# A transformer block: gated convolution, latent attention, feed-forward, gated output, final norm

A Trainium2 kernel in Tile, and a series of changes to it. Each change is traced through the code, then its result is given.

The kernel runs one transformer block on 1024 tokens, with features on the 128 partitions and tokens along the free dimension. Each fp32 operand of `gemm` is split into a rounded high part and a remainder, and `gemm` accumulates three matmuls per product in PSUM; most weights pass through `load_unit` into two-slot `whi` and `wlo` tags. Most norm statistics are summed over partitions by a ones matrix in `rbc`, whose parts are queued with `defer` on a code-side clock that `tick` advances, so they are emitted between other matmuls. PE runs its instructions in code order, while the other engines are reordered as tracked reads and writes of tiles allow. Pools open and close on the left and right sides of SBUF from phase to phase: convolution branch, attention, feed-forward, gate and final norm.

## The inputs

The reference program's inputs, by name, type and shape:

~~~text
x: float32 [1, 1024, 1024]
p: float32 [1, 1, 1024, 256]
norm_mix_g: float32 [1, 1024]
w_in: float32 [1, 1024, 1952]
conv_w: float32 [1, 3, 512]
q_norm_g: float32 [1, 256]
w_uq: float32 [1, 256, 768]
kv_norm_g: float32 [1, 128]
w_ukv: float32 [1, 128, 1024]
w_o: float32 [1, 1024, 1024]
norm_ffn_g: float32 [1, 1024]
w_up: float32 [1, 1024, 5632]
ffn_conv_w: float32 [1, 3, 5632]
ffn_conv_b: float32 [1, 5632]
w_down: float32 [1, 2816, 1024]
ple_norm_g: float32 [1, 1024]
w_ple_gate: float32 [1, 1024, 1024]
w_ple_proj: float32 [1, 256, 1024]
final_norm_g: float32 [1024]
~~~

## The kernel

This version passes the check below.

~~~python
from contextlib import ExitStack
import concourse.bass as bass
import concourse.tile as tile
from concourse import mybir
from concourse._compat import with_exitstack
F32 = mybir.dt.float32
FR = mybir.dt.float32r
I32 = mybir.dt.int32
AF = mybir.ActivationFunctionType
ALU = mybir.AluOpType
AX = mybir.AxisListType
P = 128
S = 1024
D = 1024
H = 8
NC_ = D // P
NFF = 22
EPS = 1e-6
SCALE = 96.0 ** -0.5
GROUPS = [4, 4, 4, 4, 3, 3]
V_MIX, V_FFN, V_PLE, V_FIN, V_Q, V_KV, V_CW, V_FW, V_FB = 0, 8, 16, 24, 32, 34, 35, 47, 179
NV = 223
U_CONV, U_OC, U_OM, U_UP, U_GATE, U_PROJ = 0, 12, 16, 20, 64, 72
@with_exitstack
def tile_block(ctx, tc, xT, pT, wlat, wun, wdn, wuq, wukv, vecs, cst, out):
    nc = tc.nc
    mm = nc.tensor.matmul
    act = nc.scalar.activation
    tt = nc.vector.tensor_tensor
    ptt = nc.gpsimd.tensor_tensor
    stt = nc.vector.scalar_tensor_tensor
    ctx.enter_context(tc.manual_schedule(engines={mybir.EngineType.PE}))
    def pool(name, side, bufs=1):
        st = ExitStack()
        p = st.enter_context(tc.tile_pool(name=name, bufs=bufs, side=side, reuse_waits="tile"))
        return p, st.close
    const, const_done = pool("const", "left")
    wp, wp_done = pool("wp", "left", 2)
    tmp, tmp_done = pool("tmp", "left", 4)
    ps = ctx.enter_context(tc.tile_pool(name="ps", bufs=2, space=bass.MemoryType.PSUM))
    dram = ctx.enter_context(tc.tile_pool(name="dram", bufs=1, space=bass.MemoryType.DRAM))
    f = lambda t: t.bitcast(F32)
    HALF = [slice(0, 512), slice(512, 1024)]
    tpool = [tmp]
    def ft(dt=F32, shape=None):
        return tpool[0].tile(shape or [P, S], dt, name="tmp")
    def big():
        return ps.tile([P, S], F32, name="big")
    def small():
        return ps.tile([P, 512], F32, name="small", bufs=4)
    def halves(p):
        return [p[:, s] for s in HALF]
    def pieces(acc):
        if isinstance(acc, list):
            return [(acc[i], HALF[i]) for i in range(2)]
        return [(acc, slice(0, S))]
    clock = [0.0]
    later = []
    def defer(us, fn):
        later.append((clock[0] + us, len(later), fn))
    def tick(us):
        clock[0] += us
        while True:
            due = [x for x in later if x[0] <= clock[0]]
            if not due:
                return
            x = min(due)
            later.remove(x)
            x[2]()
    def flush():
        while later:
            x = min(later)
            later.remove(x)
            x[2]()
    vec = const.tile([P, NV], F32, name="vec")
    nc.scalar.dma_start(out=vec, in_=vecs)
    ident = const.tile([P, P], F32, name="ident")
    ones = const.tile([P, 1], F32, name="ones")
    nc.vector.memset(ones, 1.0)
    eps = const.tile([P, 1], F32, name="eps")
    nc.vector.memset(eps, EPS)
    onesr = const.tile([P, P], FR, name="onesr")
    nc.vector.memset(f(onesr), 1.0)
    def vc(i):
        return vec[:, i:i + 1]
    def load_raw(src, n=1024, eng=None):
        raw = wp.tile([P, n], F32, name="wraw", bufs=3)
        (eng or nc.sync).dma_start(out=raw, in_=src)
        return raw
    def load_unit(src, n=1024):
        raw = load_raw(src, n)
        wh = wp.tile([P, n], FR, name="whi")
        wl = wp.tile([P, n], FR, name="wlo")
        act(out=wh, in_=raw, func=AF.Copy)
        ptt(out=wl, in0=raw, in1=f(wh), op=ALU.subtract)
        return wh, wl
    def gemm(acc, wh, wl, xh, xl, first, last, sl=HALF):
        hv = acc if isinstance(acc, list) else halves(acc)
        for p, s in zip(hv, sl):
            mm(p, wh, xh[:, s], start=first, stop=False)
        for p, s in zip(hv, sl):
            mm(p, wh, xl[:, s], start=False, stop=False)
        for p, s in zip(hv, sl):
            mm(p, wl, xh[:, s], start=False, stop=last)
        tick(0.00127 * sum(x.stop - x.start for x in sl))
    def blocks(acc, w, base, xh, xl, ks, n):
        for k in ks:
            c = slice((base + k) * P, (base + k) * P + P)
            gemm(acc, w[0][:, c], w[1][:, c], xh[k], xl[k], k == 0, k == n - 1)
    def unit_gemm(u, xh, xl, acc=None):
        w = load_unit(wun[u])
        acc = acc or big()
        blocks(acc, w, 0, xh, xl, range(8), 8)
        return acc
    def rsqrt(y, v, t, square):
        ts = nc.vector.tensor_scalar
        yi = y.bitcast(I32)
        ts(out=yi, in0=v.bitcast(I32), scalar1=1, scalar2=None, op0=ALU.logical_shift_right)
        ts(out=yi, in0=yi, scalar1=-1.0, scalar2=float(0x5F3759DF), op0=ALU.mult, op1=ALU.add)
        for _ in range(3):
            if square is None:
                stt(out=t, in0=y, scalar=-0.5, in1=y, op0=ALU.mult, op1=ALU.mult)
                tt(out=t, in0=t, in1=v, op=ALU.mult)
            else:
                square(out=t, in_=y, func=AF.Square)
                stt(out=t, in0=t, scalar=-0.5, in1=v, op0=ALU.mult, op1=ALU.mult)
            stt(out=y, in0=t, scalar=1.5, in1=y, op0=ALU.add, op1=ALU.mult)
    def rbc(ss, dim, r, wait, then, gap=0.5):
        n = ss.shape[1]
        sh = ft(FR)[:, 0:n]
        sl = ft(FR)[:, 0:n]
        nc.vector.tensor_copy(out=sh, in_=ss)
        tt(out=sl, in0=ss, in1=f(sh), op=ALU.subtract)
        q = ft()[:, 0:n]
        parts = [slice(c, min(c + 512, n)) for c in range(0, n, 512)]
        def part(i):
            s = parts[i]
            p = small()[:, 0:s.stop - s.start]
            mm(p, onesr, sh[:, s], start=True, stop=False)
            mm(p, onesr, sl[:, s], start=False, stop=True)
            act(out=ss[:, s], in_=p, func=AF.Identity, scale=1.0 / dim, bias=eps)
            rsqrt(r[:, s], ss[:, s], q[:, s], act)
            if i + 1 < len(parts):
                defer(gap, lambda: part(i + 1))
            else:
                then(r)
        defer(wait, lambda: part(0))
    def rbc_last(ss, dim, then):
        n = ss.shape[1] // P
        p8 = small()
        for t in range(n):
            mm(p8[:, t:t + 1], ss[:, t * P:t * P + P], ones, start=True, stop=True)
        v, y, t = [const.tile([P, n], F32, name=m) for m in ("rv", "ry", "rt")]
        nc.vector.tensor_scalar(out=v, in0=p8[:, 0:n], scalar1=1.0 / dim, scalar2=EPS, op0=ALU.mult, op1=ALU.add)
        rsqrt(y, v, t, None)
        p = small()[:, 0:n * P]
        for t in range(n):
            mm(p[:, t * P:t * P + P], y[:, t:t + 1].to_broadcast([P, P]), ident, start=True, stop=True)
        then(p)
    def conv3(src, w, bias):
        t = ft()
        if bias is None:
            act(out=t, in_=src, func=AF.Copy, scale=vc(w + 1))
        else:
            act(out=t, in_=src, func=AF.Identity, scale=vc(w + 1), bias=vc(bias))
        stt(out=t[:, 1:S], in0=src[:, 0:S - 1], scalar=vc(w), in1=t[:, 1:S], op0=ALU.mult, op1=ALU.add)
        stt(out=t[:, 0:S - 1], in0=src[:, 1:S], scalar=vc(w + 2), in1=t[:, 0:S - 1], op0=ALU.mult, op1=ALU.add)
        return t
    def split(src, hi, lo, eng=None):
        nc.scalar.copy(out=hi, in_=src)
        (eng or nc.gpsimd).tensor_tensor(out=lo, in0=src, in1=f(hi), op=ALU.subtract)
    def split_gain(x, g, hi, lo):
        act(out=hi, in_=x, func=AF.Copy, scale=g)
        stt(out=lo, in0=x, scalar=g, in1=f(hi), op0=ALU.mult, op1=ALU.subtract)
    def square_acc(ss, x, first, eng=None):
        if first:
            act(out=ss, in_=x, func=AF.Square)
        else:
            q = ft()[:, 0:x.shape[1]]
            act(out=q, in_=x, func=AF.Square)
            (eng or nc.gpsimd).tensor_tensor(out=ss, in0=ss, in1=q, op=ALU.add)
    def times(out_, acc, b):
        for p, s in pieces(acc):
            tt(out=out_[:, s], in0=p, in1=b[:, s], op=ALU.mult)
    latp, lat_done = pool("latp", "left")
    hp, h_done = pool("hp", "right")
    rawp, raw_done = pool("rawp", "right")
    qh = [latp.tile([P, S], FR, name=f"qh{i}") for i in range(2)]
    ql = [latp.tile([P, S], FR, name=f"ql{i}") for i in range(2)]
    kvh = latp.tile([P, S], FR, name="kvh")
    kvl = latp.tile([P, S], FR, name="kvl")
    T = latp.tile([P, S], F32, name="ropet")
    kth = [latp.tile([P, S], FR, name=f"kth{i}") for i in range(3)]
    ktl = [latp.tile([P, S], FR, name=f"ktl{i}") for i in range(3)]
    hh = [hp.tile([P, S], FR, name=f"hh{c}") for c in range(NC_)]
    hl = [hp.tile([P, S], FR, name=f"hl{c}") for c in range(NC_)]
    ss = rawp.tile([P, S], F32, name="ss")
    pq = [big(), big()]
    pkv = [small(), small()]
    pkr = [small(), small()]
    for c in range(NC_):
        raw = load_raw(wlat[c], 448)
        x = ft()
        if c == 0:
            for s in HALF:
                nc.sync.dma_start(out=x[:, s], in_=xT[c][:, s])
        else:
            nc.sync.dma_start(out=x, in_=xT[c])
        if c == 1:
            nc.sync.dma_start(out=ident, in_=cst[:, S:S + P])
        wh = wp.tile([P, 512], FR, name="whi")
        wl = wp.tile([P, 384], FR, name="wlo")
        nc.vector.tensor_copy(out=wh[:, 0:384], in_=raw[:, 0:384])
        nc.vector.tensor_copy(out=wh[:, 448:512], in_=raw[:, 384:448])
        for s in (HALF if c == 0 else [slice(0, S)]):
            split_gain(x[:, s], vc(V_MIX + c), hh[c][:, s], hl[c][:, s])
        tt(out=wl, in0=raw[:, 0:384], in1=f(wh)[:, 0:384], op=ALU.subtract)
        tt(out=wh[:, 384:448], in0=raw[:, 384:448], in1=f(wh)[:, 448:512], op=ALU.subtract)
        square_acc(ss, x, c == 0)
        a, z = c == 0, c == NC_ - 1
        gemm(pq[0], wh[:, 0:128], wl[:, 0:128], hh[c], hl[c], a, z)
        gemm(pq[1], wh[:, 128:256], wl[:, 128:256], hh[c], hl[c], a, z)
        gemm(pkv, wh[:, 256:384], wl[:, 256:384], hh[c], hl[c], a, z)
        for h in range(2):
            mm(pkr[h], wh[:, 384:512], hh[c][:, HALF[h]], start=a, stop=False)
        for h in range(2):
            mm(pkr[h], wh[:, 384:512], hl[c][:, HALF[h]], start=False, stop=z)
        tick(0.87)
    nc.sync.dma_start(out=T, in_=cst[:, 0:S])
    rawq = [rawp.tile([P, S], F32, name=f"rawq{i}") for i in range(2)]
    rawkv = rawp.tile([P, S], F32, name="rawkv")
    rawkr = rawp.tile([P, S], F32, name="rawkr")
    nc.vector.tensor_copy(out=rawq[0], in_=pq[0])
    nc.scalar.copy(out=rawq[1], in_=pq[1])
    krt = ft()
    for h in range(2):
        s = HALF[h]
        nc.scalar.copy(out=rawkv[:, s], in_=pkv[h])
        nc.scalar.copy(out=krt[64:128, s], in_=pkr[h][0:64])
        tt(out=rawkr[64:128, s], in0=pkr[h][64:128], in1=krt[64:128, s], op=ALU.add)
    def lat_norm(rows, dim, g, his, los):
        ssx = ft()
        for i, t in enumerate(rows):
            square_acc(ssx, t, i == 0)
        def then(r):
            for i, t in enumerate(rows):
                stt(out=t, in0=t, scalar=vc(g + i), in1=r, op0=ALU.mult, op1=ALU.mult)
                split(t, his[i], los[i])
        rbc(ssx, dim, rawp.tile([P, S], F32, name="rbc"), 9.0, then)
    r1 = [None]
    def lat_q():
        for t in rawq:
            ptt(out=t, in0=t, in1=r1[0], op=ALU.mult)
        lat_norm(rawq, 256, V_Q, qh, ql)
    def lat_kv():
        ptt(out=rawkv, in0=rawkv, in1=r1[0], op=ALU.mult)
        lat_norm([rawkv], 128, V_KV, [kvh], [kvl])
    def k_split(b, r, c, src):
        act(out=kth[b][r, c], in_=src, func=AF.Copy, scale=SCALE)
        stt(out=ktl[b][r, c], in0=src, scalar=SCALE, in1=f(kth[b])[r, c], op0=ALU.mult, op1=ALU.subtract)
    def lat_kr():
        tt(out=rawkr[64:128], in0=rawkr[64:128], in1=r1[0][64:128], op=ALU.mult)
        tt(out=rawkr[64:128], in0=rawkr[64:128], in1=T[64:128], op=ALU.mult)
        sw = ft()
        nc.scalar.copy(out=sw[64:96], in_=rawkr[96:128])
        nc.scalar.copy(out=sw[96:128], in_=rawkr[64:96])
        tt(out=sw[64:128], in0=sw[64:128], in1=rawkr[64:128], op=ALU.add)
        k_split(0, slice(64, 128), slice(0, S), sw[64:128])
        for i in range(1, 3):
            nc.vector.tensor_copy(out=kth[i][64:128], in_=f(kth[0])[64:128])
            nc.vector.tensor_copy(out=ktl[i][64:128], in_=f(ktl[0])[64:128])
    def set_r1(r):
        r1[0] = r
        defer(12, lat_q)
        defer(36, lat_kr)
        defer(44, lat_kv)
    rbc(ss, D, hp.tile([P, S], F32, name="rbc"), 6.0, set_r1)
    ycp, yc_done = pool("ycp", "left")
    yh, yl = [], []
    for b in range(4):
        pc = unit_gemm(U_CONV + 3 * b, hh, hl)
        t0 = ft()
        times(t0, pc, r1[0])
        pg = unit_gemm(U_CONV + 3 * b + 1, hh, hl)
        ptt(out=t0, in0=t0, in1=r1[0], op=ALU.mult)
        tt(out=t0, in0=pg, in1=t0, op=ALU.mult)
        t1 = conv3(t0, V_CW + 3 * b, None)
        ptt(out=t1, in0=t1, in1=r1[0], op=ALU.mult)
        pb = unit_gemm(U_CONV + 3 * b + 2, hh, hl)
        tt(out=t1, in0=pb, in1=t1, op=ALU.mult)
        a = ycp.tile([P, S], FR, name=f"ych{b}")
        z = ycp.tile([P, S], FR, name=f"ycl{b}")
        split(t1, a, z)
        yh.append(a)
        yl.append(z)
    flush()
    raw_done()
    h_done()
    yp, y_done = pool("yp", "right")
    atp, at_done = pool("atp", "right")
    YH = [yp.tile([P, S], FR, name=f"ymh{i}") for i in range(4)]
    YL = [yp.tile([P, S], FR, name=f"yml{i}") for i in range(4)]
    V = [atp.tile([P, H, P], FR, name=f"v{k}") for k in range(8)]
    kwh = atp.tile([P, 512], FR, name="kwh")
    kwl = atp.tile([P, 512], FR, name="kwl")
    raw = load_raw(wukv)
    vwh = wp.tile([P, 512], FR, name="whi")
    vwl = wp.tile([P, 512], FR, name="wlo")
    nc.scalar.copy(out=vwh, in_=raw[:, 512:1024])
    ptt(out=vwl, in0=raw[:, 512:1024], in1=f(vwh), op=ALU.subtract)
    nc.scalar.copy(out=kwh, in_=raw[:, 0:512])
    ptt(out=kwl, in0=raw[:, 0:512], in1=f(kwh), op=ALU.subtract)
    def v_chunk(k):
        c = slice(k * P, k * P + P)
        p = small()
        mm(p, kvh[:, c], vwh, start=True, stop=False)
        mm(p, kvh[:, c], vwl, start=False, stop=False)
        mm(p, kvl[:, c], vwh, start=False, stop=True)
        p3 = p.rearrange("p (h v) -> p h v", v=64)
        nc.scalar.copy(out=V[k][:, :, 0:64], in_=p3)
        tt(out=V[k][:, :, 64:128], in0=p3, in1=f(V[k])[:, :, 0:64], op=ALU.subtract)
        tick(0.65)
    def k_pair(h, n):
        p = small()
        c = slice(h * 64, h * 64 + P)
        gemm([p], kwh[:, c], kwl[:, c], kvh, kvl, True, True, [HALF[n]])
        for i in range(2):
            k_split((h + i) % 3, slice(0, 64), HALF[n], p[i * 64:i * 64 + 64])
    uq = [None]
    def q_head(h, n):
        if h % 2 == 0 and n == 0:
            uq[0] = load_unit(wuq[h // 2], 512)
        if n == 0:
            qT[h] = [atp.tile([P, S], FR, name=m, bufs=2) for m in ("qth", "qtl")]
        p = small()
        s = HALF[n]
        wh, wl = uq[0]
        for k in range(2):
            c = slice(k * 256 + (h % 2) * P, k * 256 + (h % 2) * P + P)
            gemm([p], wh[:, c], wl[:, c], qh[k], ql[k], k == 0, k == 1, [s])
        q = ft()[:, 0:512]
        tt(out=q, in0=p, in1=T[:, s], op=ALU.mult)
        split(q, qT[h][0][:, s], qT[h][1][:, s])
    qT = {}
    x1d = dram.tile([NC_, P, S], F32, name="x1d")
    for k in range(4):
        v_chunk(k)
    for d in range(NC_):
        if d % 2 == 0:
            w = load_unit(wun[U_OC + d // 2])
        x = ft()
        nc.sync.dma_start(out=x, in_=xT[d])
        p = big()
        blocks(p, w, d % 2 * 4, yh, yl, range(4), 4)
        tt(out=x, in0=p, in1=x, op=ALU.add)
        nc.sync.dma_start(out=x1d[d], in_=x)
        if d < 4:
            v_chunk(4 + d)
        if d in (3, 4):
            k_pair(0, d - 3)
        if d in (5, 6):
            q_head(0, d - 5)
    yc_done()
    ptp, pt_done = pool("ptp", "left", 2)
    E_ = {}
    PT = {}
    def scores(i):
        h = i // 8
        c = slice(i % 8 * P, i % 8 * P + P)
        qa, qz = qT[h]
        ka, kz = kth[h % 3], ktl[h % 3]
        p = big()
        for s in HALF:
            mm(p[:, s], qa[:, c], ka[:, s], start=True, stop=False)
        for s in HALF:
            mm(p[:, s], qa[:, c], kz[:, s], start=False, stop=False)
        for s in HALF:
            mm(p[:, s], qz[:, c], ka[:, s], start=False, stop=True)
        m = const.tile([P, 1], F32, name="mx", bufs=4)
        su = const.tile([P, 1], F32, name="sm", bufs=4)
        nc.vector.tensor_reduce(m, p, AX.X, ALU.max, negate=True)
        e = ft()
        act(out=e, in_=p, func=AF.Exp, bias=m, accum_out=su)
        nc.vector.reciprocal(out=su, in_=su)
        if i % 8 in (0, 2, 3, 5, 6):
            act(out=e, in_=e, func=AF.Copy, scale=su)
        else:
            nc.vector.tensor_scalar(out=e, in0=e, scalar1=su, scalar2=None, op0=ALU.mult)
        E_[i] = e
        tick(1.3)
    def transposes(i):
        if i % 2 == 0:
            PT[i // 2] = (ptp.tile([P, 8, 256], FR, name="pth"), ptp.tile([P, 8, 256], FR, name="ptl"))
        pth, ptl = PT[i // 2]
        e = E_.pop(i)
        qs = slice(i % 2 * P, i % 2 * P + P)
        for g in range(2):
            t = small().rearrange("p (k q) -> p k q", q=P)
            for k in range(4):
                nc.tensor.transpose(t[:, k, :], e[:, (g * 4 + k) * P:(g * 4 + k) * P + P], ident)
            ks = slice(g * 4, g * 4 + 4)
            nc.scalar.copy(out=pth[:, ks, qs], in_=t)
            tt(out=ptl[:, ks, qs], in0=t, in1=f(pth)[:, ks, qs], op=ALU.subtract)
        tick(0.87)
    def values(j):
        h = j // 4
        pth, ptl = PT.pop(j)
        o = small()[:, 0:256]
        for k in range(8):
            if k < 7:
                mm(o, V[k][:, h, :], pth[:, k, :], start=k == 0, stop=False)
            mm(o[0:64], V[k][:, h, 0:64], ptl[:, k, :], start=False, stop=False)
        mm(o, V[7][:, h, :], pth[:, 7, :], start=False, stop=True)
        b = slice(h % 2 * 64, h % 2 * 64 + 64)
        c = slice(j % 4 * 256, j % 4 * 256 + 256)
        y = yp.tile([P, 256], F32, name="yt", bufs=3)
        nc.scalar.copy(out=y[b], in_=o[64:128])
        tt(out=y[b], in0=o[0:64], in1=y[b], op=ALU.add)
        nc.vector.tensor_copy(out=YH[h // 2][b, c], in_=y[b])
        ptt(out=YL[h // 2][b, c], in0=y[b], in1=f(YH[h // 2])[b, c], op=ALU.subtract)
        tick(1.75)
    NT = 8 * H
    scores(0)
    scores(1)
    for i in range(NT):
        h = i // 8
        if i + 2 < NT:
            scores(i + 2)
        transposes(i)
        if i % 2 == 0 and i >= 2:
            values(i // 2 - 1)
        if i % 8 in (0, 1) and h % 2 == 1 and h < H - 1:
            k_pair(h + 1, i % 8)
        if i % 8 in (2, 4) and h < H - 1:
            q_head(h + 1, i % 8 // 2 - 1)
    at_done()
    pt_done()
    lat_done()
    xp, x_done = pool("xp", "left")
    x1 = [xp.tile([P, S], F32, name=f"x{c}") for c in range(NC_)]
    for d in range(NC_):
        nc.sync.dma_start(out=x1[d], in_=x1d[d])
    accs = {}
    ws = {}
    def out_mla(d, ks):
        if d % 2 == 0 and ks[0] == 0:
            ws[d // 2] = load_unit(wun[U_OM + d // 2])
        if d not in accs:
            accs[d] = [small(), small()] if d == 2 else big()
        blocks(accs[d], ws[d // 2], d % 2 * 4, YH, YL, ks, 4)
    out_mla(0, [0, 1, 2])
    out_mla(1, [0, 1, 2])
    values(NT // 2 - 1)
    out_mla(2, [0, 1, 2])
    ss = xp.tile([P, S], F32, name="ss")
    hh = [xp.tile([P, S], FR, name=f"hh{c}") for c in range(NC_)]
    hl = [xp.tile([P, S], FR, name=f"hl{c}") for c in range(NC_)]
    for d in range(NC_):
        out_mla(d, [3] if d < 3 else [0, 1, 2, 3])
        for p, s in pieces(accs[d]):
            tt(out=x1[d][:, s], in0=p, in1=x1[d][:, s], op=ALU.add)
        split_gain(x1[d], vc(V_FFN + d), hh[d], hl[d])
        square_acc(ss, x1[d], d == 0)
    y_done()
    gp, g_done = pool("gp", "right", 6)
    tmpb, tmpb_done = pool("tmpb", "right", 4)
    tpools = [tmp, tmpb]
    cnt = [0]
    r2 = [None]
    pend = []
    def ff_evac(c, j, acc, ab):
        a = ft()
        times(a, acc, r2[0])
        ab.append(conv3(a, V_FW + 3 * (2 * c + j), V_FB + 2 * c + j))
        if j == 0:
            act(out=ab[0], in_=ab[0], func=AF.Silu)
        else:
            g, u = ab
            tt(out=g, in0=g, in1=u, op=ALU.mult)
            a = gp.tile([P, S], FR, name="guh")
            z = gp.tile([P, S], FR, name="gul")
            split(g, a, z)
            done[c] = (a, z)
    def ff_chunk(c):
        ab = []
        tpool[0] = tmpb if c % 2 else tmp
        for j in range(2):
            acc = unit_gemm(U_UP + 2 * c + j, hh, hl, [small(), small()] if c == 1 and j == 0 else None)
            if r2[0] is None:
                pend.append((c, j, acc, ab))
            else:
                ff_evac(c, j, acc, ab)
    def set_r2(r):
        r2[0] = r
        while pend:
            ff_evac(*pend.pop(0))
    ph, wj = [], []
    def prep(src, lst):
        raw = load_raw(src)
        pair = (gp.tile([P, S], FR, name="guh"), gp.tile([P, S], FR, name="gul"))
        split(raw, *pair, nc.vector)
        lst.append(pair)
    done = {}
    rbc(ss, D, xp.tile([P, S], F32, name="rbc"), 9.0, set_r2)
    nxt = 0
    col = 0
    c0 = 0
    for g, n in enumerate(GROUPS):
        last = g == len(GROUPS) - 1
        ahead = c0 + n + 1 if g < len(GROUPS) - 2 else NFF
        while nxt < ahead:
            ff_chunk(nxt)
            nxt += 1
        for d in range(NC_):
            if last and d in (0, 1, 3):
                prep(*[(pT[0], ph), (pT[1], ph), None, (wun[U_PROJ], wj)][d])
            if d % 2 == 0:
                w = load_unit(wdn[:, col:col + 2 * n * P], 2 * n * P)
                col += 2 * n * P
            p = big()
            blocks(p, w, d % 2 * n, [done[c0 + k][0] for k in range(n)], [done[c0 + k][1] for k in range(n)], range(n), n)
            tt(out=x1[d], in0=p, in1=x1[d], op=ALU.add)
            if last:
                if d == 0:
                    ss = xp.tile([P, S], F32, name="ss")
                    hh, hl = [], []
                hh.append(xp.tile([P, S], FR, name=f"hh{d}"))
                hl.append(xp.tile([P, S], FR, name=f"hl{d}"))
                split_gain(x1[d], vc(V_PLE + d), hh[d], hl[d])
                square_acc(ss, x1[d], d == 0)
        c0 += n
    prep(wun[U_PROJ + 1], wj)
    r3 = [None]
    gate_pend = []
    PARTS = [(0, 512), (512, 768), (768, 1024)]
    sf = [xp.tile([P, b - a], F32, name=f"sf{i}") for i, (a, b) in enumerate(PARTS)]
    def gate_evac(i, d, pg, pj):
        a, b = PARTS[i]
        s = slice(a, b)
        g = ft()[:, 0:b - a]
        tt(out=g, in0=pg, in1=r3[0][:, s], op=ALU.mult)
        act(out=g, in_=g, func=AF.Sigmoid)
        tt(out=g, in0=pj, in1=g, op=ALU.mult)
        tt(out=x1[d][:, s], in0=x1[d][:, s], in1=g, op=ALU.add)
        square_acc(sf[i], x1[d][:, s], d == 0, nc.vector)
    def set_r3(r):
        r3[0] = r
        while gate_pend:
            gate_evac(*gate_pend.pop(0))
    def final(i):
        a, b = PARTS[i]
        def run(r):
            def put(d):
                o = x1[d][:, a:b]
                stt(out=o, in0=o, scalar=vc(V_FIN + d), in1=r, op0=ALU.mult, op1=ALU.mult)
                (nc.scalar if b == S and d % 2 else nc.sync).dma_start(out=out[d][:, a:b], in_=o)
            for d in range(NC_):
                if b == S:
                    put(d)
                else:
                    defer(1.0 + 2.2 * d, lambda d=d: put(d))
        return run
    rbc(ss, D, xp.tile([P, S], F32, name="rbc"), 8.0, set_r3)
    for i, (a, b) in enumerate(PARTS):
        s = slice(a, b)
        for d in range(NC_):
            w = load_unit(wun[U_GATE + d])
            if i == 0 and d in (2, 3):
                pg, pj = small(), small()
            else:
                p = big()
                pg, pj = p[:, 0:b - a], p[:, 512:512 + b - a]
            for k in range(2):
                c = slice((d % 4 * 2 + k) * P, (d % 4 * 2 + k) * P + P)
                gemm([pj], wj[d // 4][0][:, c], wj[d // 4][1][:, c], ph[k][0], ph[k][1], k == 0, k == 1, [s])
            for k in range(NC_):
                c = slice(k * P, k * P + P)
                gemm([pg], w[0][:, c], w[1][:, c], hh[k], hl[k], k == 0, k == NC_ - 1, [s])
            if r3[0] is None:
                gate_pend.append((i, d, pg, pj))
            else:
                gate_evac(i, d, pg, pj)
        if b < S:
            rbc(sf[i], D, xp.tile([P, b - a], F32, name="rf"), 5.0, final(i))
        else:
            rbc_last(sf[i], D, final(i))
    flush()
    tmpb_done()
    g_done()
    x_done()
    tmp_done()
    wp_done()
    const_done()
def _constants():
    import numpy as np
    dim = 32
    pos = np.arange(S, dtype=np.float32)
    inv = (np.float32(10000.0) ** (-np.arange(0, dim, 2, dtype=np.float32) / np.float32(dim))).astype(np.float32)
    ang = pos[None, :] * inv[:, None]
    cos, sin = np.cos(ang), np.sin(ang)
    c = np.zeros((P, S + P), np.float32)
    c[0:64, 0:S] = 1.0
    c[64:80, 0:S] = cos
    c[80:96, 0:S] = cos
    c[96:112, 0:S] = -sin
    c[112:128, 0:S] = sin
    c[:, S:] = np.eye(P, dtype=np.float32)
    return c
def kernel(**inputs):
    import numpy as np
    import concourse.bacc as bacc
    from concourse.bass_utils import run_bass_kernel_spmd
    a = {k: np.asarray(v) for k, v in inputs.items()}
    cat = np.concatenate
    def chunks(w):
        return w.reshape(-1, P, w.shape[1])
    def unit(w):
        return np.ascontiguousarray(chunks(w).transpose(1, 0, 2)).reshape(P, -1)
    def units_dk(w, per):
        k, n = w.shape[0] // P, w.shape[1] // P
        t = w.reshape(k, P, n // per, per, P).transpose(2, 1, 3, 0, 4)
        return [t[i].reshape(P, -1) for i in range(n // per)]
    w_in, w_o, w_up, w_dn = a["w_in"][0], a["w_o"][0], a["w_up"][0], a["w_down"][0]
    us = []
    for b in range(4):
        for o in (0, 1024, 512):
            us.append(unit(w_in[:, o + b * P:o + b * P + P]))
    us += units_dk(w_o[0:512], 2)
    us += units_dk(w_o[512:1024], 2)
    for c in range(NFF):
        for o in (0, NFF * P):
            us.append(unit(w_up[:, o + c * P:o + c * P + P]))
    dn = []
    c0 = 0
    for n in GROUPS:
        dn += units_dk(w_dn[c0 * P:(c0 + n) * P], 2)
        c0 += n
    for d in range(NC_):
        us.append(unit(a["w_ple_gate"][0][:, d * P:d * P + P]))
    us += units_dk(a["w_ple_proj"][0], 4)
    def swap(w):
        return cat([w[..., 16:32], w[..., 0:16]], -1)
    kr = w_in[:, 1920:1952]
    wlat = cat([w_in[:, 1536:1952], swap(kr)], 1).reshape(NC_, P, 448)
    uq = a["w_uq"][0].reshape(2, P, H, 96)
    uq = cat([uq, swap(uq[..., 64:96])], -1)
    uq = uq.reshape(2, P, 4, 256).transpose(2, 1, 0, 3).reshape(4, P, 512)
    ukv = a["w_ukv"][0].reshape(P, H, 2, 64).transpose(0, 2, 1, 3).reshape(P, 1024)
    def col(v):
        return v.reshape(-1, P).T
    def convw(w):
        n = w.shape[1] // P
        return w.reshape(3, n, P).transpose(2, 1, 0)
    fw = convw(a["ffn_conv_w"][0]).reshape(P, 2, NFF, 3).transpose(0, 2, 1, 3).reshape(P, -1)
    fb = col(a["ffn_conv_b"][0]).reshape(P, 2, NFF).transpose(0, 2, 1).reshape(P, -1)
    vecs = cat([col(a["norm_mix_g"][0]), col(a["norm_ffn_g"][0]), col(a["ple_norm_g"][0]),
                col(a["final_norm_g"]), col(a["q_norm_g"][0]), col(a["kv_norm_g"][0]),
                convw(a["conv_w"][0]).reshape(P, -1), fw, fb], 1)
    arrs = {
        "xT": a["x"][0].T.reshape(NC_, P, S),
        "pT": a["p"][0, 0].T.reshape(2, P, S),
        "wlat": wlat,
        "wun": np.stack(us),
        "wdn": cat(dn, 1),
        "wuq": uq,
        "wukv": ukv,
        "vecs": vecs,
        "cst": _constants(),
    }
    nc = bacc.Bacc("TRN2", target_bir_lowering=False, num_devices=1, dynamic_dma_scratch_size=1024)
    arrays, args = {}, []
    for k, v in arrs.items():
        v = np.ascontiguousarray(v)
        assert v.dtype == np.float32
        arrays[f"in_{k}_dram"] = v
        args.append(nc.dram_tensor(f"in_{k}_dram", v.shape, F32, kind="ExternalInput").ap())
    args.append(nc.dram_tensor("out_0_dram", (NC_, P, S), F32, kind="ExternalOutput").ap())
    with tile.TileContext(nc, schedule_with_timeline_sim=True) as tc:
        tile_block(tc, *args)
    r = run_bass_kernel_spmd(nc, [arrays], core_ids=[0])
    o = r.results[0]["out_0_dram"]
    return np.ascontiguousarray(o.reshape(D, S).T).reshape(1, S, D)
~~~

## The check

Each version is built for the chip and then run in the instruction-level simulator with its race detector on. The run must end, and the outputs must be finite and agree with the reference within bounds. A version can fail by a data race (a PSUM bank conflict among them), a semaphore race, a deadlock, NaN or inf, wrong values, a read of memory that it has not written, or a refusal by the build. The simulator fills memory that was never written with NaN and refuses most reads of bytes that still belong to an earlier tile. Tile gives a tile its slot at its first write; tiles of one tag take their slots in the order in which the code first writes them, while other ready work may be reordered; a deadlock over slots is found when the kernel is built.

## Change 1, to the kernel above

This one passes the check and is taken as given; some later changes start from it.

~~~diff
--- before.py
+++ after.py
@@ -118,17 +118,13 @@
         ts(out=yi, in0=v.bitcast(I32), scalar1=1, scalar2=None, op0=ALU.logical_shift_right)
         ts(out=yi, in0=yi, scalar1=-1.0, scalar2=float(0x5F3759DF), op0=ALU.mult, op1=ALU.add)
         for _ in range(3):
-            if square is None:
-                stt(out=t, in0=y, scalar=-0.5, in1=y, op0=ALU.mult, op1=ALU.mult)
-                tt(out=t, in0=t, in1=v, op=ALU.mult)
-            else:
-                square(out=t, in_=y, func=AF.Square)
-                stt(out=t, in0=t, scalar=-0.5, in1=v, op0=ALU.mult, op1=ALU.mult)
+            act(out=t, in_=y, func=AF.Square)
+            stt(out=t, in0=t, scalar=-0.5, in1=v, op0=ALU.mult, op1=ALU.mult)
             stt(out=y, in0=t, scalar=1.5, in1=y, op0=ALU.add, op1=ALU.mult)
-    def rbc(ss, dim, r, wait, then, gap=0.5):
+    def rbc(ss, dim, r, wait, then, gap=0.5, sh=None, sl=None):
         n = ss.shape[1]
-        sh = ft(FR)[:, 0:n]
-        sl = ft(FR)[:, 0:n]
+        sh = sh or ft(FR)[:, 0:n]
+        sl = sl or ft(FR)[:, 0:n]
         nc.vector.tensor_copy(out=sh, in_=ss)
         tt(out=sl, in0=ss, in1=f(sh), op=ALU.subtract)
         q = ft()[:, 0:n]
~~~

## Change 2, on top of change 1

~~~diff
--- before.py
+++ after.py
@@ -112,7 +112,7 @@
         acc = acc or big()
         blocks(acc, w, 0, xh, xl, range(8), 8)
         return acc
-    def rsqrt(y, v, t, square):
+    def rsqrt(y, v, t):
         ts = nc.vector.tensor_scalar
         yi = y.bitcast(I32)
         ts(out=yi, in0=v.bitcast(I32), scalar1=1, scalar2=None, op0=ALU.logical_shift_right)
@@ -135,7 +135,7 @@
             mm(p, onesr, sh[:, s], start=True, stop=False)
             mm(p, onesr, sl[:, s], start=False, stop=True)
             act(out=ss[:, s], in_=p, func=AF.Identity, scale=1.0 / dim, bias=eps)
-            rsqrt(r[:, s], ss[:, s], q[:, s], act)
+            rsqrt(r[:, s], ss[:, s], q[:, s])
             if i + 1 < len(parts):
                 defer(gap, lambda: part(i + 1))
             else:
@@ -148,7 +148,11 @@
             mm(p8[:, t:t + 1], ss[:, t * P:t * P + P], ones, start=True, stop=True)
         v, y, t = [const.tile([P, n], F32, name=m) for m in ("rv", "ry", "rt")]
         nc.vector.tensor_scalar(out=v, in0=p8[:, 0:n], scalar1=1.0 / dim, scalar2=EPS, op0=ALU.mult, op1=ALU.add)
-        rsqrt(y, v, t, None)
+        act(out=t, in_=v, func=AF.Sqrt)
+        nc.vector.reciprocal(out=y, in_=t)
+        stt(out=t, in0=y, scalar=-0.5, in1=y, op0=ALU.mult, op1=ALU.mult)
+        tt(out=t, in0=t, in1=v, op=ALU.mult)
+        stt(out=y, in0=t, scalar=1.5, in1=y, op0=ALU.add, op1=ALU.mult)
         p = small()[:, 0:n * P]
         for t in range(n):
             mm(p[:, t * P:t * P + P], y[:, t:t + 1].to_broadcast([P, P]), ident, start=True, stop=True)
@@ -235,14 +239,14 @@
         nc.scalar.copy(out=krt[64:128, s], in_=pkr[h][0:64])
         tt(out=rawkr[64:128, s], in0=pkr[h][64:128], in1=krt[64:128, s], op=ALU.add)
     def lat_norm(rows, dim, g, his, los):
-        ssx = ft()
         for i, t in enumerate(rows):
-            square_acc(ssx, t, i == 0)
+            square_acc(ss, t, i == 0)
         def then(r):
             for i, t in enumerate(rows):
                 stt(out=t, in0=t, scalar=vc(g + i), in1=r, op0=ALU.mult, op1=ALU.mult)
                 split(t, his[i], los[i])
-        rbc(ssx, dim, rawp.tile([P, S], F32, name="rbc"), 9.0, then)
+        r = rawp.tile([P, S], F32, name="rbc")
+        defer(14.0, lambda: rbc(ss, dim, r, 6.0, then, sh=kth[1], sl=kth[2]))
     r1 = [None]
     def lat_q():
         for t in rawq:
@@ -267,9 +271,9 @@
             nc.vector.tensor_copy(out=ktl[i][64:128], in_=f(ktl[0])[64:128])
     def set_r1(r):
         r1[0] = r
-        defer(12, lat_q)
-        defer(36, lat_kr)
-        defer(44, lat_kv)
+        defer(10, lat_q)
+        defer(42, lat_kv)
+        defer(80, lat_kr)
     rbc(ss, D, hp.tile([P, S], F32, name="rbc"), 6.0, set_r1)
     ycp, yc_done = pool("ycp", "left")
     yh, yl = [], []
@@ -300,8 +304,8 @@
     kwh = atp.tile([P, 512], FR, name="kwh")
     kwl = atp.tile([P, 512], FR, name="kwl")
     raw = load_raw(wukv)
-    vwh = wp.tile([P, 512], FR, name="whi")
-    vwl = wp.tile([P, 512], FR, name="wlo")
+    vwh = atp.tile([P, 512], FR, name="vwh")
+    vwl = atp.tile([P, 512], FR, name="vwl")
     nc.scalar.copy(out=vwh, in_=raw[:, 512:1024])
     ptt(out=vwl, in0=raw[:, 512:1024], in1=f(vwh), op=ALU.subtract)
     nc.scalar.copy(out=kwh, in_=raw[:, 0:512])
@@ -339,23 +343,31 @@
         split(q, qT[h][0][:, s], qT[h][1][:, s])
     qT = {}
     x1d = dram.tile([NC_, P, S], F32, name="x1d")
-    for k in range(4):
+    oc = {}
+    ow = {}
+    def out_conv(d, ks):
+        if d % 2 == 0 and ks[0] == 0:
+            ow[d // 2] = load_unit(wun[U_OC + d // 2])
+        if d not in oc:
+            oc[d] = big()
+        blocks(oc[d], ow[d // 2], d % 2 * 4, yh, yl, ks, 4)
+        if ks[-1] == 3:
+            x = ft()
+            nc.sync.dma_start(out=x, in_=xT[d])
+            tt(out=x, in0=oc[d], in1=x, op=ALU.add)
+            nc.sync.dma_start(out=x1d[d], in_=x)
+    out_conv(0, [0, 1, 2])
+    out_conv(1, [0, 1, 2])
+    for k in range(2):
         v_chunk(k)
-    for d in range(NC_):
-        if d % 2 == 0:
-            w = load_unit(wun[U_OC + d // 2])
-        x = ft()
-        nc.sync.dma_start(out=x, in_=xT[d])
-        p = big()
-        blocks(p, w, d % 2 * 4, yh, yl, range(4), 4)
-        tt(out=x, in0=p, in1=x, op=ALU.add)
-        nc.sync.dma_start(out=x1d[d], in_=x)
-        if d < 4:
-            v_chunk(4 + d)
+        out_conv(k, [3])
+    for d in range(2, NC_):
+        out_conv(d, [0, 1, 2, 3])
+        v_chunk(d)
         if d in (3, 4):
             k_pair(0, d - 3)
-        if d in (5, 6):
-            q_head(0, d - 5)
+        if d in (4, 5):
+            q_head(0, d - 4)
     yc_done()
     ptp, pt_done = pool("ptp", "left", 2)
     E_ = {}
@@ -412,7 +424,7 @@
         y = yp.tile([P, 256], F32, name="yt", bufs=3)
         nc.scalar.copy(out=y[b], in_=o[64:128])
         tt(out=y[b], in0=o[0:64], in1=y[b], op=ALU.add)
-        nc.vector.tensor_copy(out=YH[h // 2][b, c], in_=y[b])
+        nc.gpsimd.tensor_copy(out=YH[h // 2][b, c], in_=y[b])
         ptt(out=YL[h // 2][b, c], in0=y[b], in1=f(YH[h // 2])[b, c], op=ALU.subtract)
         tick(1.75)
     NT = 8 * H
@@ -536,9 +548,14 @@
         g = ft()[:, 0:b - a]
         tt(out=g, in0=pg, in1=r3[0][:, s], op=ALU.mult)
         act(out=g, in_=g, func=AF.Sigmoid)
-        tt(out=g, in0=pj, in1=g, op=ALU.mult)
-        tt(out=x1[d][:, s], in0=x1[d][:, s], in1=g, op=ALU.add)
+        if b == S and d == NC_ - 1:
+            act(out=const.tile([P, 1], F32, name="warm"), in_=g[:, 0:1], func=AF.Sqrt)
+        z = ft()[:, 0:b - a]
+        tt(out=z, in0=pj, in1=g, op=ALU.mult)
+        tt(out=x1[d][:, s], in0=x1[d][:, s], in1=z, op=ALU.add)
         square_acc(sf[i], x1[d][:, s], d == 0, nc.vector)
+        if b == S and d < 3:
+            act(out=x1[d][:, s], in_=x1[d][:, s], func=AF.Copy, scale=vc(V_FIN + d))
     def set_r3(r):
         r3[0] = r
         while gate_pend:
@@ -546,15 +563,21 @@
     def final(i):
         a, b = PARTS[i]
         def run(r):
+            if b == S:
+                rs = ft()[:, 0:b - a]
+                nc.scalar.copy(out=rs, in_=r)
             def put(d):
                 o = x1[d][:, a:b]
-                stt(out=o, in0=o, scalar=vc(V_FIN + d), in1=r, op0=ALU.mult, op1=ALU.mult)
+                if b == S and d < 3:
+                    ptt(out=o, in0=o, in1=rs, op=ALU.mult)
+                else:
+                    stt(out=o, in0=o, scalar=vc(V_FIN + d), in1=r, op0=ALU.mult, op1=ALU.mult)
                 (nc.scalar if b == S and d % 2 else nc.sync).dma_start(out=out[d][:, a:b], in_=o)
             for d in range(NC_):
                 if b == S:
                     put(d)
                 else:
-                    defer(1.0 + 2.2 * d, lambda d=d: put(d))
+                    defer(6.0 + 2.4 * d, lambda d=d: put(d))
         return run
     rbc(ss, D, xp.tile([P, S], F32, name="rbc"), 8.0, set_r3)
     for i, (a, b) in enumerate(PARTS):
~~~

The change reuses `ss`, `kth[1]` and `kth[2]` as scratch for deferred norms, moves `vwh` and `vwl` to `atp`, reorders the output convolution and reworks the final scaling. Two things are to be checked: whether each norm finishes with `ss`, `kth[1]` and `kth[2]` before the next writer reaches them, and whether the two `whi` and `wlo` slots suffice for `ow` and `uq` in PE order.

A 1024-column `gemm` ticks 1.30 µs; the convolution loop has 96 of them. The first norm's last read of `ss` is emitted just before `set_r1`. Counted from there, `lat_q` writes `ss` at 10.4, its `rbc` fills `kth[1]` and `kth[2]` at 24.7, and its two parts and `then` are emitted at 31.2 and 32.5. `lat_kv` rewrites `ss` at 42.9, refills the scratch at 57.2 and ends at 65.0. `lat_kr` writes rows 64 to 127 of `kth[1]` and `kth[2]` at 80.6. Each writer is emitted after the previous norm's last reader, and tracked accesses keep that order.

`whi` and `wlo` have two slots each. `ow[0]` and `ow[1]` take both. `ow[2]`, at `d == 4`, takes the slot of `ow[0]`, last read in `out_conv(1, [3])`. `uq`, in `q_head(0, 0)`, takes that of `ow[1]`, last read at `d == 3`. `ow[3]`, at `d == 6`, takes that of `ow[2]`, last read at `d == 5`. `uq` stays through `q_head(1, 1)`; the next load, in `q_head(2, 0)`, takes the slot of `ow[3]`. Every slot is freed by matmuls earlier in PE order.

Verdict: it passes the check.

Result: the version passed the check.

## Change 3, on top of change 2

~~~diff
--- before.py
+++ after.py
@@ -79,6 +79,8 @@
     nc.vector.memset(ones, 1.0)
     eps = const.tile([P, 1], F32, name="eps")
     nc.vector.memset(eps, EPS)
+    warm = const.tile([P, 1], F32, name="warm")
+    act(out=warm, in_=eps, func=AF.Copy)
     onesr = const.tile([P, P], FR, name="onesr")
     nc.vector.memset(f(onesr), 1.0)
     def vc(i):
@@ -212,8 +214,13 @@
         wl = wp.tile([P, 384], FR, name="wlo")
         nc.vector.tensor_copy(out=wh[:, 0:384], in_=raw[:, 0:384])
         nc.vector.tensor_copy(out=wh[:, 448:512], in_=raw[:, 384:448])
-        for s in (HALF if c == 0 else [slice(0, S)]):
-            split_gain(x[:, s], vc(V_MIX + c), hh[c][:, s], hl[c][:, s])
+        if c == 0:
+            for s in HALF:
+                nc.vector.tensor_scalar(out=hh[c][:, s], in0=x[:, s], scalar1=vc(V_MIX), scalar2=None, op0=ALU.mult)
+            for s in HALF:
+                stt(out=hl[c][:, s], in0=x[:, s], scalar=vc(V_MIX), in1=f(hh[c])[:, s], op0=ALU.mult, op1=ALU.subtract)
+        else:
+            split_gain(x, vc(V_MIX + c), hh[c], hl[c])
         tt(out=wl, in0=raw[:, 0:384], in1=f(wh)[:, 0:384], op=ALU.subtract)
         tt(out=wh[:, 384:448], in0=raw[:, 384:448], in1=f(wh)[:, 448:512], op=ALU.subtract)
         square_acc(ss, x, c == 0)
@@ -349,27 +356,15 @@
         if d % 2 == 0 and ks[0] == 0:
             ow[d // 2] = load_unit(wun[U_OC + d // 2])
         if d not in oc:
-            oc[d] = big()
+            oc[d] = [small(), small()] if d == 7 else big()
         blocks(oc[d], ow[d // 2], d % 2 * 4, yh, yl, ks, 4)
         if ks[-1] == 3:
             x = ft()
             nc.sync.dma_start(out=x, in_=xT[d])
-            tt(out=x, in0=oc[d], in1=x, op=ALU.add)
+            for p, s in pieces(oc[d]):
+                tt(out=x[:, s], in0=p, in1=x[:, s], op=ALU.add)
             nc.sync.dma_start(out=x1d[d], in_=x)
-    out_conv(0, [0, 1, 2])
-    out_conv(1, [0, 1, 2])
-    for k in range(2):
-        v_chunk(k)
-        out_conv(k, [3])
-    for d in range(2, NC_):
-        out_conv(d, [0, 1, 2, 3])
-        v_chunk(d)
-        if d in (3, 4):
-            k_pair(0, d - 3)
-        if d in (4, 5):
-            q_head(0, d - 4)
-    yc_done()
-    ptp, pt_done = pool("ptp", "left", 2)
+    NT = 8 * H
     E_ = {}
     PT = {}
     def scores(i):
@@ -427,9 +422,24 @@
         nc.gpsimd.tensor_copy(out=YH[h // 2][b, c], in_=y[b])
         ptt(out=YL[h // 2][b, c], in0=y[b], in1=f(YH[h // 2])[b, c], op=ALU.subtract)
         tick(1.75)
-    NT = 8 * H
-    scores(0)
-    scores(1)
+    out_conv(0, [0, 1, 2])
+    out_conv(1, [0, 1, 2])
+    for k in range(2):
+        v_chunk(k)
+        out_conv(k, [3])
+    for d in range(2, NC_):
+        if d == 7:
+            scores(0)
+        out_conv(d, [0, 1, 2, 3])
+        if d == 7:
+            scores(1)
+        v_chunk(d)
+        if d in (3, 4):
+            k_pair(0, d - 3)
+        if d in (4, 5):
+            q_head(0, d - 4)
+    yc_done()
+    ptp, pt_done = pool("ptp", "left", 2)
     for i in range(NT):
         h = i // 8
         if i + 2 < NT:
@@ -549,12 +559,12 @@
         tt(out=g, in0=pg, in1=r3[0][:, s], op=ALU.mult)
         act(out=g, in_=g, func=AF.Sigmoid)
         if b == S and d == NC_ - 1:
-            act(out=const.tile([P, 1], F32, name="warm"), in_=g[:, 0:1], func=AF.Sqrt)
+            act(out=warm, in_=g[:, 0:1], func=AF.Sqrt)
         z = ft()[:, 0:b - a]
         tt(out=z, in0=pj, in1=g, op=ALU.mult)
         tt(out=x1[d][:, s], in0=x1[d][:, s], in1=z, op=ALU.add)
         square_acc(sf[i], x1[d][:, s], d == 0, nc.vector)
-        if b == S and d < 3:
+        if b == S and d in (0, 1, 4):
             act(out=x1[d][:, s], in_=x1[d][:, s], func=AF.Copy, scale=vc(V_FIN + d))
     def set_r3(r):
         r3[0] = r
@@ -562,22 +572,30 @@
             gate_evac(*gate_pend.pop(0))
     def final(i):
         a, b = PARTS[i]
+        def put(d, o, r):
+            stt(out=o, in0=x1[d][:, a:b], scalar=vc(V_FIN + d), in1=r, op0=ALU.mult, op1=ALU.mult)
+        def put_late(d, r):
+            o = x1[d][:, a:b]
+            put(d, o, r)
+            nc.sync.dma_start(out=out[d][:, a:b], in_=o)
         def run(r):
-            if b == S:
-                rs = ft()[:, 0:b - a]
-                nc.scalar.copy(out=rs, in_=r)
-            def put(d):
-                o = x1[d][:, a:b]
-                if b == S and d < 3:
-                    ptt(out=o, in0=o, in1=rs, op=ALU.mult)
-                else:
-                    stt(out=o, in0=o, scalar=vc(V_FIN + d), in1=r, op0=ALU.mult, op1=ALU.mult)
-                (nc.scalar if b == S and d % 2 else nc.sync).dma_start(out=out[d][:, a:b], in_=o)
-            for d in range(NC_):
-                if b == S:
-                    put(d)
-                else:
-                    defer(6.0 + 2.4 * d, lambda d=d: put(d))
+            if b < S:
+                for d in range(NC_):
+                    defer(9.0 + 2.0 * d, lambda d=d: put_late(d, r))
+                return
+            tpool[0] = tmpb
+            rs = ft()[:, 0:b - a]
+            nc.scalar.copy(out=rs, in_=r)
+            for i, (d0, d1) in enumerate(((2, 3), (0, 5), (1, 6), (4, 7))):
+                tpool[0] = tmp if i < 3 else tmpb
+                o = ft(F32, [P, 2, b - a])
+                for j, d in enumerate((d0, d1)):
+                    if d in (0, 1, 4):
+                        ptt(out=o[:, j], in0=x1[d][:, a:b], in1=rs, op=ALU.mult)
+                    else:
+                        put(d, o[:, j], r)
+                eng = nc.scalar if i % 2 else nc.sync
+                eng.dma_start(out=out[d0:d1 + 1:d1 - d0, :, a:b].rearrange("d p t -> p d t"), in_=o)
         return run
     rbc(ss, D, xp.tile([P, S], F32, name="rbc"), 8.0, set_r3)
     for i, (a, b) in enumerate(PARTS):
@@ -586,9 +604,12 @@
             w = load_unit(wun[U_GATE + d])
             if i == 0 and d in (2, 3):
                 pg, pj = small(), small()
+            elif i == 0:
+                p = big()
+                pg, pj = p[:, 0:512], p[:, 512:1024]
             else:
-                p = big()
-                pg, pj = p[:, 0:b - a], p[:, 512:512 + b - a]
+                p = small()
+                pg, pj = p[:, 0:256], p[:, 256:512]
             for k in range(2):
                 c = slice((d % 4 * 2 + k) * P, (d % 4 * 2 + k) * P + P)
                 gemm([pj], wj[d // 4][0][:, c], wj[d // 4][1][:, c], ph[k][0], ph[k][1], k == 0, k == 1, [s])
~~~

The change issues `scores(0)` and `scores(1)` around the last `out_conv`, puts later gate products in one `small` tile, and stores the last columns in pairs from `tmp` and `tmpb` tiles. Two things are to be checked: whether `pj` keeps its finished sums while `pg` accumulates in the same bank, and whether `scores(0)` finds head 0's `qT` and `kth` complete.

For `i` of 1 and 2, `pg` is columns 0 to 255 and `pj` columns 256 to 511 of one `small` tile, which is one 2 KiB bank. `pj` is finished first: two trips of three matmuls, the first with `start=True`. `pg` then takes eight trips of three, again opening with `start=True`. The Trainium skill's PSUM page states that such a matmul clears the written bits of the whole bank but leaves the data. No later matmul targets `pj`, so its cleared bits are never consulted and its sums remain. `pg` sets its own bits and adds onto them. `gate_evac` is emitted after all thirty matmuls and reads both halves.

`scores(0)` stands at `d == 7`. `q_head(0, 0)` at `d == 4` and `q_head(0, 1)` at `d == 5` write the two column halves of `qT[0]`. `k_pair(0, 0)` at 3 and `k_pair(0, 1)` at 4 write rows 0 to 63 of `kth[0]` and `ktl[0]`. Rows 64 to 127 come from `lat_kr`, emitted before `flush()` returns. All these writes precede the reads in code, and the tracked dependencies make the matmuls wait for them.

Verdict: it passes the check.

Result: the version passed the check.

## Change 4, on top of change 1

~~~diff
--- before.py
+++ after.py
@@ -112,7 +112,7 @@
         acc = acc or big()
         blocks(acc, w, 0, xh, xl, range(8), 8)
         return acc
-    def rsqrt(y, v, t, square):
+    def rsqrt(y, v, t):
         ts = nc.vector.tensor_scalar
         yi = y.bitcast(I32)
         ts(out=yi, in0=v.bitcast(I32), scalar1=1, scalar2=None, op0=ALU.logical_shift_right)
@@ -121,13 +121,13 @@
             act(out=t, in_=y, func=AF.Square)
             stt(out=t, in0=t, scalar=-0.5, in1=v, op0=ALU.mult, op1=ALU.mult)
             stt(out=y, in0=t, scalar=1.5, in1=y, op0=ALU.add, op1=ALU.mult)
-    def rbc(ss, dim, r, wait, then, gap=0.5, sh=None, sl=None):
+    def rbc(ss, dim, r, wait, then, gap=0.5, sh=None, q=None):
         n = ss.shape[1]
         sh = sh or ft(FR)[:, 0:n]
-        sl = sl or ft(FR)[:, 0:n]
+        sl = ft(FR)[:, 0:n]
         nc.vector.tensor_copy(out=sh, in_=ss)
         tt(out=sl, in0=ss, in1=f(sh), op=ALU.subtract)
-        q = ft()[:, 0:n]
+        q = q or ft()[:, 0:n]
         parts = [slice(c, min(c + 512, n)) for c in range(0, n, 512)]
         def part(i):
             s = parts[i]
@@ -135,7 +135,7 @@
             mm(p, onesr, sh[:, s], start=True, stop=False)
             mm(p, onesr, sl[:, s], start=False, stop=True)
             act(out=ss[:, s], in_=p, func=AF.Identity, scale=1.0 / dim, bias=eps)
-            rsqrt(r[:, s], ss[:, s], q[:, s], act)
+            rsqrt(r[:, s], ss[:, s], q[:, s])
             if i + 1 < len(parts):
                 defer(gap, lambda: part(i + 1))
             else:
@@ -148,7 +148,11 @@
             mm(p8[:, t:t + 1], ss[:, t * P:t * P + P], ones, start=True, stop=True)
         v, y, t = [const.tile([P, n], F32, name=m) for m in ("rv", "ry", "rt")]
         nc.vector.tensor_scalar(out=v, in0=p8[:, 0:n], scalar1=1.0 / dim, scalar2=EPS, op0=ALU.mult, op1=ALU.add)
-        rsqrt(y, v, t, None)
+        act(out=t, in_=v, func=AF.Sqrt)
+        nc.vector.reciprocal(out=y, in_=t)
+        stt(out=t, in0=y, scalar=-0.5, in1=y, op0=ALU.mult, op1=ALU.mult)
+        tt(out=t, in0=t, in1=v, op=ALU.mult)
+        stt(out=y, in0=t, scalar=1.5, in1=y, op0=ALU.add, op1=ALU.mult)
         p = small()[:, 0:n * P]
         for t in range(n):
             mm(p[:, t * P:t * P + P], y[:, t:t + 1].to_broadcast([P, P]), ident, start=True, stop=True)
@@ -235,14 +239,15 @@
         nc.scalar.copy(out=krt[64:128, s], in_=pkr[h][0:64])
         tt(out=rawkr[64:128, s], in0=pkr[h][64:128], in1=krt[64:128, s], op=ALU.add)
     def lat_norm(rows, dim, g, his, los):
-        ssx = ft()
         for i, t in enumerate(rows):
-            square_acc(ssx, t, i == 0)
+            square_acc(ss, t, i == 0)
         def then(r):
             for i, t in enumerate(rows):
                 stt(out=t, in0=t, scalar=vc(g + i), in1=r, op0=ALU.mult, op1=ALU.mult)
                 split(t, his[i], los[i])
-        rbc(ssx, dim, rawp.tile([P, S], F32, name="rbc"), 9.0, then)
+        r = rawp.tile([P, S], F32, name="rbc")
+        sh = rawp.tile([P, S], FR, name="sh")
+        defer(14.0, lambda: rbc(ss, dim, r, 6.0, then, sh=sh, q=rawkr))
     r1 = [None]
     def lat_q():
         for t in rawq:
@@ -267,9 +272,9 @@
             nc.vector.tensor_copy(out=ktl[i][64:128], in_=f(ktl[0])[64:128])
     def set_r1(r):
         r1[0] = r
-        defer(12, lat_q)
-        defer(36, lat_kr)
-        defer(44, lat_kv)
+        defer(8, lat_kr)
+        defer(14, lat_q)
+        defer(50, lat_kv)
     rbc(ss, D, hp.tile([P, S], F32, name="rbc"), 6.0, set_r1)
     ycp, yc_done = pool("ycp", "left")
     yh, yl = [], []
@@ -300,8 +305,8 @@
     kwh = atp.tile([P, 512], FR, name="kwh")
     kwl = atp.tile([P, 512], FR, name="kwl")
     raw = load_raw(wukv)
-    vwh = wp.tile([P, 512], FR, name="whi")
-    vwl = wp.tile([P, 512], FR, name="wlo")
+    vwh = atp.tile([P, 512], FR, name="vwh")
+    vwl = atp.tile([P, 512], FR, name="vwl")
     nc.scalar.copy(out=vwh, in_=raw[:, 512:1024])
     ptt(out=vwl, in0=raw[:, 512:1024], in1=f(vwh), op=ALU.subtract)
     nc.scalar.copy(out=kwh, in_=raw[:, 0:512])
@@ -412,7 +417,7 @@
         y = yp.tile([P, 256], F32, name="yt", bufs=3)
         nc.scalar.copy(out=y[b], in_=o[64:128])
         tt(out=y[b], in0=o[0:64], in1=y[b], op=ALU.add)
-        nc.vector.tensor_copy(out=YH[h // 2][b, c], in_=y[b])
+        nc.gpsimd.tensor_copy(out=YH[h // 2][b, c], in_=y[b])
         ptt(out=YL[h // 2][b, c], in0=y[b], in1=f(YH[h // 2])[b, c], op=ALU.subtract)
         tick(1.75)
     NT = 8 * H
@@ -536,9 +541,13 @@
         g = ft()[:, 0:b - a]
         tt(out=g, in0=pg, in1=r3[0][:, s], op=ALU.mult)
         act(out=g, in_=g, func=AF.Sigmoid)
+        if b == S and d == NC_ - 1:
+            act(out=const.tile([P, 1], F32, name="warm"), in_=g[:, 0:1], func=AF.Sqrt)
         tt(out=g, in0=pj, in1=g, op=ALU.mult)
         tt(out=x1[d][:, s], in0=x1[d][:, s], in1=g, op=ALU.add)
         square_acc(sf[i], x1[d][:, s], d == 0, nc.vector)
+        if b == S and d < 3:
+            act(out=x1[d][:, s], in_=x1[d][:, s], func=AF.Copy, scale=vc(V_FIN + d))
     def set_r3(r):
         r3[0] = r
         while gate_pend:
@@ -546,15 +555,21 @@
     def final(i):
         a, b = PARTS[i]
         def run(r):
+            if b == S:
+                rs = ft()[:, 0:b - a]
+                nc.scalar.copy(out=rs, in_=r)
             def put(d):
                 o = x1[d][:, a:b]
-                stt(out=o, in0=o, scalar=vc(V_FIN + d), in1=r, op0=ALU.mult, op1=ALU.mult)
+                if b == S and d < 3:
+                    ptt(out=o, in0=o, in1=rs, op=ALU.mult)
+                else:
+                    stt(out=o, in0=o, scalar=vc(V_FIN + d), in1=r, op0=ALU.mult, op1=ALU.mult)
                 (nc.scalar if b == S and d % 2 else nc.sync).dma_start(out=out[d][:, a:b], in_=o)
             for d in range(NC_):
                 if b == S:
                     put(d)
                 else:
-                    defer(1.0 + 2.2 * d, lambda d=d: put(d))
+                    defer(6.0 + 2.4 * d, lambda d=d: put(d))
         return run
     rbc(ss, D, xp.tile([P, S], F32, name="rbc"), 8.0, set_r3)
     for i, (a, b) in enumerate(PARTS):
~~~

The change gives deferred latent norms a new `rawp` tile `sh` and `rawkr` as `q`, runs `lat_kr` first, moves `vwh` and `vwl` to `atp`, and reworks the final scaling. Two things are to be checked: whether `lat_kr` has finished reading `rawkr` before `rbc` writes it as `q`, and whether `rawp` with `sh` fits in SBUF beside `hp` and the left-side pools, `ycp` included.

`set_r1` defers `lat_kr` by 8, `lat_q` by 14 and `lat_kv` by 50. `lat_kr` reads `rawkr` for the last time in the `tt` that adds it to `sw`. `lat_q` defers its `rbc` by a further 14.0, and `rbc` writes `q`, now `rawkr`, first in `part(0)`, 6.0 later. The last read is thus emitted long before the first scratch write, and tracked accesses keep that order. This place holds.

The pool `ycp` opens while `hp` and `rawp` are open, because `raw_done()` and `h_done()` follow the convolution loop. A `[P, S]` fp32 tile takes 4 KiB per partition. `wp` has 3 + 2 + 2 slots, 28 KiB; `tmp` has 4, 16 KiB; `latp` holds 13 tiles, 52 KiB. `hp` holds 16 plus `rbc`, 68 KiB. `rawp` holds `ss`, two `rawq`, `rawkv`, `rawkr`, `rbc` and now `sh`, 28 KiB.

Those sum to 192 KiB. `ycp` needs eight tiles, 32 KiB, making 224 KiB, the whole active partition on the Trainium skill's SBUF page. `const` needs over 1.8 KiB more, and the DMA scratch 1024 bytes. `ycp` cannot be placed, and the build stops.

Verdict: the build refuses it.

Result: the version was refused by the build.

~~~text
ValueError: Not enough space for pool "ycp" with 32 kb per partition, max_allocated=0 in MemoryType.SB. There was 28.53125 kb per partition left
  Pool allocated at kernel.py:35
  line 690, in kernel: tile_block(tc, *args)
~~~

## Change 5, on top of change 2

~~~diff
--- before.py
+++ after.py
@@ -304,8 +304,8 @@
     kwh = atp.tile([P, 512], FR, name="kwh")
     kwl = atp.tile([P, 512], FR, name="kwl")
     raw = load_raw(wukv)
-    vwh = atp.tile([P, 512], FR, name="vwh")
-    vwl = atp.tile([P, 512], FR, name="vwl")
+    vwh = wp.tile([P, 512], FR, name="whi")
+    vwl = wp.tile([P, 512], FR, name="wlo")
     nc.scalar.copy(out=vwh, in_=raw[:, 512:1024])
     ptt(out=vwl, in0=raw[:, 512:1024], in1=f(vwh), op=ALU.subtract)
     nc.scalar.copy(out=kwh, in_=raw[:, 0:512])
~~~

The change allocates `vwh` and `vwl` from `wp` under the tags `whi` and `wlo` instead of giving them their own tiles in `atp`. Two things are to be checked: whether the `vwl` subtraction reads `vwh` after its rounding copy, and whether two slots per tag serve `vwh` and `vwl`, live until `v_chunk(7)`, together with the `ow` and `uq` weights loaded meanwhile.

`nc.scalar.copy(out=vwh, ...)` rounds the value weights, and the `ptt` on the next line reads `f(vwh)`. That is a tracked read after a write, so the subtraction waits for the copy. This place holds.

`whi` has two slots. `vwh` takes one, and every `v_chunk` through `v_chunk(7)` reads it, so it stays until the end of the `d` loop. The other slot serves `ow[0]`, freed by `out_conv(1, [3])`, then `ow[1]`, freed at `d == 3`, then `ow[2]`, loaded at `d == 4` and read again by `out_conv(5, ...)`.

Still at `d == 4`, `q_head(0, 0)` calls `load_unit(wuq[h // 2], 512)`. Its `act(out=wh, ...)` needs a third `whi` slot while `vwh` and `ow[2]` hold both. `ow[2]` is freed only by matmuls at `d == 5`, and `vwh` only by `v_chunk(7)`. PE keeps code order, so both stand behind the `q_head(0, 0)` matmuls, which wait for that weight. The circle is closed. The raw loads of `uq`, `ow[3]` and the next `uq` then fill the three `wraw` slots behind it, and a fourth load waits too.

Verdict: it deadlocks.

Result: the version deadlocked.

~~~text
DeadlockException: Deadlock detected!
Tile whi_1535 (needed by I-1537, InstActivation from kernel.py::94) is waiting for a slot of tag 'whi' (without tag= or offset=, a tile's tag is its name) of pool 'wp' (bufs=2); all of that tag's slots are held by whi_1317, whi_1486.
Tile wraw_2886 (needed by I-2887, InstDMACopy from kernel.py::88) is waiting for a slot of tag 'wraw' (without tag= or offset=, a tile's tag is its name) of pool 'wp' (bufs=3); all of that tag's slots are held by wraw_1533, wraw_1598, wraw_2176.
If the tiles on a line above must be live at the same time, raise bufs= for their tag or give some of them another tag.
  line 697, in kernel: with tile.TileContext(nc, schedule_with_timeline_sim=True) as tc:
~~~

## Change 6, on top of change 2

~~~diff
--- before.py
+++ after.py
@@ -239,8 +239,9 @@
         nc.scalar.copy(out=krt[64:128, s], in_=pkr[h][0:64])
         tt(out=rawkr[64:128, s], in0=pkr[h][64:128], in1=krt[64:128, s], op=ALU.add)
     def lat_norm(rows, dim, g, his, los):
+        ssx = ft()
         for i, t in enumerate(rows):
-            square_acc(ss, t, i == 0)
+            square_acc(ssx, t, i == 0)
         def then(r):
             for i, t in enumerate(rows):
                 stt(out=t, in0=t, scalar=vc(g + i), in1=r, op0=ALU.mult, op1=ALU.mult)
~~~

The change makes `lat_norm` accumulate the squares of its rows in a `tmp` tile `ssx`, while the deferred `rbc` call keeps its arguments. Two things are to be checked: whether the `tmp` slots suffice for `ssx` beside the convolution's tiles, and whether the tile passed to `rbc` holds the sum of squares of the rows that `then` scales.

`ssx` is a `tmp` tile, one of four slots. `square_acc` writes it from the first row, and for `lat_q` adds a second row through another `tmp` tile. These writers need only `rawq` or `rawkv` and no later matmul, and nothing after the loop reads `ssx`. Its slot is released when the squares are done, and the convolution's `t0` and `t` fit beside the two. No wait becomes circular.

The deferred call is still `rbc(ss, dim, r, 6.0, then, sh=kth[1], sl=kth[2])`. With the squares going to `ssx`, the last writer of `ss` before `lat_q` is the first norm's `act(out=ss[:, s], in_=p, func=AF.Identity, scale=1.0 / dim, bias=eps)`. `ss` therefore holds `m + eps` on all 128 partitions, `m` being the column's mean square of `x`.

For `lat_q`, `onesr` sums 128 equal rows and divides by 256, so `r` is the inverse root of about half of `m`. The call for `lat_kv` sums that stored result and divides by 128, which returns the same quantity. Neither factor contains the latent rows. `then` scales `rawq` and `rawkv` by a statistic of `x`, so queries, keys and values are wrong though every access is ordered.

Verdict: it gives wrong values.

Result: the version gave wrong values.

~~~text
output 0 (1, 1024, 1024): relative error 1.037e+00 (under 2e-2 is asked for); farthest at (0, 910, 487): 574.005615234375 for -402.68212890625
~~~
